# A change to a kernel

A Trainium2 kernel in raw Bass. Each change is traced through the code before it is run; then its result is given, and at the end why.

## The inputs

From the reference program:

~~~python
D_MODEL = 1024
BATCH = 1
SEQ = 1024
DEPTH = 2
CTX_LEN = 256
GRID_W = 64
N_MIXERS = 2
NA_HEADS = 16
NA_HEAD_DIM = D_MODEL // NA_HEADS
NA_WIN_ROWS = 8
NA_WIN_COLS = 16
DIFF_HEADS = 8
DIFF_HEAD_DIM = D_MODEL // (2 * DIFF_HEADS)
ROPE_THETA = 10000.0
Q_BLOCK = 128
N_EXPERTS = 16
N_GROUPS = 4
EXPERTS_PER_GROUP = N_EXPERTS // N_GROUPS
TOP_K = 2
D_EXPERT = 1024
N_MOD = 6
NORM_EPS = 1e-6
N_NA_LAYERS = (DEPTH + 1) // 2
N_DIFF_LAYERS = DEPTH // 2
kernel_name = "hybrid_natten_diffattn_grouped_moe_dit"
_drawn_inputs = setup_inputs
def setup_inputs(seed: int = 0) -> dict:
    key = jax.random.key(seed)
    ks = jax.random.split(key, 19)
    d = D_MODEL
    inv = d ** -0.5
    def normal(k, shape, std):
        return jax.random.normal(k, shape, jnp.float32) * std
    return {
        "x": normal(ks[0], (BATCH, SEQ, d), 1.0),
        "c": normal(ks[1], (BATCH, d), 1.0),
        "ctx": normal(ks[2], (BATCH, CTX_LEN, d), 1.0),
        "c_ctx": normal(ks[3], (d,), 1.0),
        "mod_w": normal(ks[4], (DEPTH, d, N_MOD * d), 0.5 * inv),
        "mod_b": normal(ks[5], (DEPTH, N_MOD * d), 0.02),
        "norm_mix": 1.0 + normal(ks[6], (DEPTH, d), 0.02),
        "norm_ffn": 1.0 + normal(ks[7], (DEPTH, d), 0.02),
        "w_qkv": normal(ks[8], (DEPTH, d, 3 * d), inv),
        "w_o": normal(ks[9], (DEPTH, d, d), inv),
        "na_rpb": normal(ks[10], (N_NA_LAYERS, NA_HEADS, 2 * NA_WIN_ROWS - 1, 2 * NA_WIN_COLS - 1), 0.1),
        "diff_lambda": normal(ks[11], (N_DIFF_LAYERS, 4, DIFF_HEAD_DIM), 0.1),
        "diff_subln": 1.0 + normal(ks[12], (N_DIFF_LAYERS, 2 * DIFF_HEAD_DIM), 0.02),
        "router_w": normal(ks[13], (d, N_EXPERTS), inv),
        "router_b": normal(ks[14], (N_EXPERTS,), 0.01),
        "expert_w_gate": normal(ks[15], (DEPTH, N_EXPERTS, d, D_EXPERT), inv),
        "expert_w_up": normal(ks[16], (DEPTH, N_EXPERTS, d, D_EXPERT), inv),
        "expert_w_down": normal(ks[17], (DEPTH, N_EXPERTS, D_EXPERT, d), D_EXPERT ** -0.5),
        "final_norm": 1.0 + normal(ks[18], (d,), 0.02),
    }
def setup_inputs(seed=0):
    import zlib
    import numpy as np
    out = dict(_drawn_inputs(seed))
    spreads = {}
    factors = {'norm_mix': 3.398, 'na_rpb': 4.908, 'diff_subln': 8.0, 'final_norm': 2.908}
    for name, (base, spread) in spreads.items():
        noise = np.random.default_rng([zlib.crc32(name.encode()), seed]).standard_normal(out[name].shape)
        drawn = base * np.exp(spread * noise) if base else spread * noise
        out[name] = jnp.asarray(drawn.astype(out[name].dtype))
    for name, factor in factors.items():
        out[name] = (out[name] * factor).astype(out[name].dtype)
    return out
~~~

## The kernel

This version passes the check below. Parts that the changes do not touch are left out, as marked.

~~~python
import math
from contextlib import ExitStack
from dataclasses import dataclass
import concourse.bass as bass
import numpy as np
from concourse import mybir
F32 = mybir.dt.float32
I32 = mybir.dt.int32
ACT = mybir.ActivationFunctionType
ALU = mybir.AluOpType
AX = mybir.AxisListType
P = 128
D = 1024
KD = D // P
SEQ, CTX = 1024, 256
LT, CT = SEQ // P, CTX // P
NT = LT + CT
NTOK = SEQ + CTX
GRID_W = 64
HALF = 512
# ... lines 21 to 24 left out
HD = 64
SCALE = HD ** -0.5
# ... lines 27 to 30 left out
NEAR = 3 * P
# ... lines 32 to 40 left out
RANKS = (tuple(range(FIXED)), (0, 12, 1, 13, 2, 14, 3, 4, 9, 5, 10, 6, 11, 7, 8))
BEHIND = FIXED - FIRST[1]
ITEMS = tuple(tuple(r[n] for n in o) for r, o in zip(ROOMS, RANKS))
BLOCKS0 = tuple([sum(-(-m // P) for m in r[:n]) for n in range(NE)] for r in ITEMS)
SLOT0 = tuple([n * P for n in b] for b in BLOCKS0)
RESTS = tuple(2 * TILES[l] * P // REST[l] + NE for l in range(2))
SLOTS = tuple(SLOT0[l][FIXED] + (RESTS[l] + 1) * P for l in range(2))
NBLOCKS = tuple(n // P for n in SLOTS)
# ... lines 49 to 78 left out
    both = rows[:, None, :, None] & cols.reshape(P, 3, 1, BLOCK_W)
# ... lines 80 to 122 left out
def build(nc, a):
# ... lines 124 to 145 left out
    with top:
# ... lines 147 to 154 left out
        ps = top.enter_context(nc.psum_tensor("ps", [P, 8 * HALF], F32))
        bank = lambda n, c0=0, c1=HALF: ps[:, n * HALF + c0:n * HALF + c1]
# ... lines 157 to 165 left out
        def unit_rows(eng, tile, l, u, done, store):
            for q in range(4):
                flat = slice(u * UNIT + q * HALF, u * UNIT + (q + 1) * HALF)
# ... lines 169 to 242 left out
        def project_chunk(dst, hT, wq, kind, c0, w):
            for k in range(KD):
                m = nc.tensor.matmul(dst, wq[:, 0 if kind == "q" else 1, k, :], hT[:, k, c0:c0 + w],
# ... lines 246 to 251 left out
        def mix_norm(l, source, hT, wq, w_in):
            T = NT
            with ExitStack() as c:
# ... lines 255 to 267 left out
                col = lambda t: slice(t * P, (t + 1) * P)
                tbank = lambda t: 3 + 2 * (t % 2)
                step_range = range(T + 5)
                at = lambda u, lag: 0 <= u - lag < T
# ... lines 272 to 288 left out
                def _(pe):
# ... lines 290 to 302 left out
                    for u in step_range:
                        if at(u, L_TR):
# ... lines 305 to 312 left out
                def _(act):
                    for u in step_range:
                        if at(u, L_SQ):
# ... lines 316 to 318 left out
                            if source is None:
                                for n, (t0, t1) in enumerate(loads):
# ... lines 321 to 325 left out
                        if at(u, L_EV):
# ... lines 327 to 336 left out
                def _(dve):
                    for u in step_range:
                        if source == "combine" and at(u, 0):
# ... lines 340 to 344 left out
                        if at(u, L_SC):
# ... lines 346 to 350 left out
                        if at(u, L_EV) and on_act(u - L_EV) == 1:
# ... lines 352 to 358 left out
                def _(pool):
# ... lines 360 to 367 left out
                    for u in step_range:
                        if at(u, L_RS):
# ... lines 370 to 377 left out
        def ffn_norm(l, rw, oT, wo, wo_in, wq, s_st):
# ... lines 379 to 382 left out
            with ExitStack() as c:
# ... lines 384 to 410 left out
                col = lambda t: slice((t % 2) * P, (t % 2 + 1) * P)
# ... lines 412 to 414 left out
                low, high = slice(0, HALF), slice(HALF, D)
# ... lines 416 to 418 left out
                def _(sp):
                    for v in range(streams):
                        for n, r in enumerate((4, 3)):
# ... lines 422 to 426 left out
                    for v in range(streams):
                        for n, r in enumerate((4, 3)):
# ... lines 429 to 720 left out
        def neighbourhood(hT, oT, wo_in, wq, w_in):
            with ExitStack() as c:
                qT = sb(c, "na_qT", [P, 2, NTOK])
                kT = sb(c, "na_kT", [P, 2, NTOK])
# ... lines 725 to 733 left out
                T_INT, T_EDGE, T_ALL = 0, NEAR + CTX, 2 * (NEAR + CTX)
# ... lines 735 to 743 left out
                scaled = [n for n, (l, u) in enumerate(UNITS) if u != 1]
# ... lines 745 to 750 left out
                s_mm, s_qk, s_v, s_S, s_pre, s_max, s_exp, s_rl, s_nm, s_T, s_pT, s_o, s_oT, s_raw, s_tab = (
# ... lines 752 to 759 left out
                lo, hi = slice(0, HALF), slice(HALF, SEQ)
# ... lines 761 to 765 left out
                N_INT, N_LAT = 6, LT
                chunks = (("q", 0, 512), ("q", 512, 512), ("q", 1024, 256), ("k", 0, 512), ("k", 512, 512), ("k", 1024, 256),
                          ("v", 0, 4), ("v", 4, 4), ("v", 8, 2))
                NM, NQK = len(chunks), 6
# ... lines 770 to 773 left out
                def table(i):
                    t = order[i]
                    at = T_INT if i < N_INT else T_EDGE + P if t == 0 else T_EDGE - CTX if t == LT - 1 else T_INT + NEAR
                    return slice(at, at + len(near_keys(t)) * P)
# ... lines 778 to 788 left out
                NR = r0[-1]
                S = lambda h, c0, c1: ps[:, h * 2 * HALF + c0:h * 2 * HALF + c1]
# ... lines 791 to 793 left out
                half = lambda h: slice(h * HD, (h + 1) * HD)
# ... lines 795 to 872 left out
                def _(pool):
# ... lines 874 to 879 left out
                    def tables(g, first):
                        pool.wait_ge(s_raw, (g + 1) * 96)
                        if not first:
                            pool.wait_ge(s_pre, g * 2 * NS - 2 * (NS - N_INT))
# ... lines 884 to 887 left out
                        if not first:
                            pool.wait_ge(s_pre, g * 2 * NS - 2 * (NS - N_LAT))
# ... lines 890 to 925 left out
                def _(pe):
                    def some(b, z, ks):
                        kind, c0, w = z
                        for k in ks:
                            m = nc.tensor.matmul(bank(b, 0, w), wq[:, 0 if kind == "q" else 1, k, :], hT[:, k, c0:c0 + w],
                                                 start=k == 0, stop=k == KD - 1)
                        return m
                    def tiles(b, z, which):
                        kind, c0, w = z
                        for t in which:
                            for k in range(KD):
                                m = nc.tensor.matmul(bank(b, t * P, (t + 1) * P), hT[:, k, (c0 + t) * P:(c0 + t + 1) * P],
                                                     wq[:, 2, k, :], start=k == 0, stop=k == KD - 1)
                        return m
                    def project(g, n):
                        kind, c0, w = chunks[n]
                        if n % 3 == 0:
                            pe.wait_ge(w_in["qkv".index(kind)], (g + 1) * 16)
                        if n == 0:
                            pe.wait_ge(s_v, g * 3)
                        elif n <= NQK:
                            pe.wait_ge(s_qk, g * NQK + n)
                        else:
                            pe.wait_ge(s_v, g * 3 + n - NQK)
# ... lines 950 to 954 left out
                    def product(g, n):
                        d = 7 * (g - STR0) + 1
                        if n == 0:
                            pe.wait_ge(s_v, g * 3)
# ... lines 959 to 982 left out
                    def context(g):
                        pe.wait_ge(s_td, 7 * (g - STR0) + 8)
                        for j in range(2):
                            for k in range(KD):
                                m = nc.tensor.matmul(bank(PROJ, j * CTX, (j + 1) * CTX), wq[:, j, k, :], hT[:, k, SEQ:NTOK], start=k == 0, stop=k == KD - 1)
                        m.then_inc(s_pr, 1)
                    def value_chunk(g, n):
# ... lines 990 to 992 left out
                        else:
                            pe.wait_ge(s_v, g * 3 + n)
                        z = chunks[NQK + n]
                        tiles(PROJ, z, range(z[2])).then_inc(s_vm, 1)
                    def scores(g, par, i, summed=False):
# ... lines 998 to 1003 left out
                        pe.wait_ge(s_pre, g * 2 * NS + 2 * i)
                        ps_ = parts(i)
                        for n, (c0, k0, w) in enumerate(ps_):
                            for h in range(2):
                                m = nc.tensor.matmul(S(h, c0, c0 + w), qT[half(h), par, t * P:(t + 1) * P], kT[half(h), par, k0:k0 + w],
                                                     start=True, stop=True)
                                if n == len(ps_) - 1:
                                    m.then_inc(s_S, 1)
                    def transposes(g, i, first=False):
# ... lines 1013 to 1018 left out
                        if n > 4:
                            if not first or i:
# ... lines 1021 to 1024 left out
                    def values(g, par, i, first):
                        if i == 0:
                            pe.wait_ge(s_v, g * 3 + 3)
                        pe.wait_ge(s_pT, g * NR + r0[i + 1])
                        if not first or i:
                            pe.wait_ge(s_oT, g * NS + i)
                        ks = near_keys(order[i])
                        for n, k in enumerate(ks):
# ... lines 1033 to 1036 left out
                    def modulate(g, i):
                        p = g * NS + i
                        pe.wait_ge(s_pT, g * NR + r0[i + 1] + 1)
# ... lines 1040 to 1045 left out
                    def group(g, par, first=False, last=False, mod=False):
                        for i in range(NS):
                            values(g, par, i, first)
# ... lines 1049 to 1082 left out
                    for n in range(len(EARLY), LATE):
                        kind, c0, w = ahead[n]
# ... lines 1085 to 1093 left out
                    group(0, 0, first=True, mod=True)
# ... lines 1095 to 1103 left out
                def _(dve):
                    def take_values(g, par, n, b, z=None):
                        kind, t0, w = z or chunks[n]
                        dve.wait_ge(s_mm, g * NM + n + 1)
                        nc.vector.tensor_copy(V[:, par, t0:t0 + w, :], bank(b, 0, w * P).rearrange("p (t n) -> p t n", n=P)).then_inc(s_v, 1)
                    def summed(g, par, i):
# ... lines 1110 to 1113 left out
                        if i == 0:
                            dve.wait_ge(s_ta, 3 * (g - STR0) + 1)
                            v.tensor_tensor(qT[:, par, lo], u_sum, bank(PROJ), ALU.add).then_inc(s_td, 1)
# ... lines 1117 to 1121 left out
                        elif i == 3:
                            dve.wait_ge(s_td, d + 3)
                            v.tensor_tensor(qT[:, par, hi], w_sum, bank(PROJ), ALU.add).then_inc(s_td, 1)
                        elif i == 4:
                            v.tensor_tensor(kT[:, par, hi], w_sum, bank(PROJ), ALU.add).then_inc(s_td, 1)
                            v.tensor_tensor(u_sum, u_sum, bank(PROJ), ALU.add).then_inc(s_td, 1)
                        elif i == 5:
                            dve.wait_ge(s_td, d + 6)
                            v.tensor_tensor(kT[:, par, lo], u_sum, bank(PROJ), ALU.add).then_inc(s_td, 1)
                        elif i > 6:
                            kind, t0, w = chunks[NQK + i - 7]
                            dve.wait_ge(s_vm, 3 * (g - STR0) + i - 6)
                            v.tensor_copy(V[:, par, t0:t0 + w, :], bank(PROJ, 0, w * P).rearrange("p (t n) -> p t n", n=P)).then_inc(s_v, 1)
                    def biased(g, i):
# ... lines 1136 to 1140 left out
                        for h in range(2):
                            dve.wait_ge(s_S, g * 2 * NS + 2 * i + h + 1)
                            nc.vector.tensor_tensor_reduce(out=pb[:, i % 2, h, 0:w], in0=S(h, 0, w), in1=tb[:, h, table(i)], scale=1.0, scalar=NEG,
                                                           op0=ALU.add, op1=ALU.max, accum_out=mx[:, h:h + 1]).then_inc(s_pre, 1)
                        dve.wait_ge(s_pre, g * 2 * NS + 2 * i + 2)
# ... lines 1146 to 1156 left out
                    def add_piece(p):
# ... lines 1158 to 1164 left out
                        if p % 4 == 3 and n in scaled:
# ... lines 1166 to 1168 left out
                            half = slice(2 * QUART, P) if UNITS[n][1] == 0 else slice(0, 2 * QUART)
# ... lines 1170 to 1195 left out
                def _(act):
                    def take(par, z, b):
                        kind, c0, w = z
                        if kind == "q":
                            nc.scalar.activation(qT[:, par, c0:c0 + w], bank(b, 0, w), ACT.Copy, scale=SCALE).then_inc(s_qk, 1)
                        else:
                            nc.scalar.activation(kT[:, par, c0:c0 + w], bank(b, 0, w), ACT.Copy).then_inc(s_qk, 1)
# ... lines 1203 to 1208 left out
                    def take_probs(g, i):
                        n = min(len(near_keys(order[i])), 4)
                        for h in range(2):
                            act.wait_ge(s_T, g * NR + r0[i] + h + 1)
                            nc.scalar.activation(pT[:, h, 0:n * P], PT(h)[:, 0:n * P], ACT.Copy).then_inc(s_pT, 1)
                        if rounds(i) > 2:
                            act.wait_ge(s_T, g * NR + r0[i] + 3)
                            nc.scalar.activation(pT[:, :, 4 * P:5 * P], FIFTH, ACT.Copy).then_inc(s_pT, 1)
# ... lines 1217 to 1220 left out
                    def take_context(g, par):
                        act.wait_ge(s_pr, 8 * (g - STR0) + 8)
                        nc.scalar.activation(qT[:, par, SEQ:NTOK], bank(PROJ, 0, CTX), ACT.Copy).then_inc(s_ta, 1)
                        nc.scalar.activation(kT[:, par, SEQ:NTOK], bank(PROJ, CTX, 2 * CTX), ACT.Copy).then_inc(s_ta, 1)
# ... lines 1225 to 1255 left out
        def differential(hT, oT, wo_in, wq, w_in):
            with ExitStack() as c:
                qT = sb(c, "df_qT", [P, 2, SEQ])
                kT = sb(c, "df_kT", [P, 2, NTOK])
# ... lines 1260 to 1266 left out
                spare = (kT[:, 0, :], V[:, 0, :, :].rearrange("p t n -> p (t n)"))
                third = trig[:, :, :].rearrange("p a n -> p (a n)")[:, 0:NTOK]
                closing = lambda g: isinstance(g, int) and g == GROUPS - 1
                def maps(g, t):
                    if not closing(g):
                        return pr
                    return (pr[0], spare[0], third)[t % 3], (pr[1], spare[1])[t % 2]
                zero = sb(c, "df_zero", [P, 1])
                mx = sb(c, "df_max", [P, 2, 2, 3])
                nmx = sb(c, "df_negmax", [P, 2, 2])
                ls = sb(c, "df_sum", [P, 2, 2])
                rl = sb(c, "df_suminv", [P, 2, 2])
                cf = sb(c, "df_weight", [P, 1])
                lam = sb(c, "lam", [P, 4, HD])
                lamt = sb(c, "lamt", [P, 2, HD])
                lams = sb(c, "lams", [P, 6])
                gsub = sb(c, "gsub", [P, 1])
                oraw = sb(c, "df_out", [P, 2, P])
                osq = sb(c, "df_square", [P, P])
                oss = sb(c, "df_sumsq", [P, 3])
                osb = sb(c, "df_normed", [P, 2, P])
                s_mm, s_qk, s_v, s_S, s_pre, s_max, s_exp, s_T, s_pT, s_o, s_cf, s_dif, s_on, s_osb, s_oTp, s_oT, s_sin, s_cos, s_rot, s_lin, s_lam, s_zero = (
                    sem(c, n) for n in ("df_projected", "df_qk_taken", "df_v_taken", "df_scores", "df_scores_taken", "df_max", "df_exp",
                                        "df_transposed", "df_probsT_ready", "df_pv", "df_weight_steps", "df_combined", "df_norm_steps",
                                        "df_out_ready", "df_outT_psum", "df_outT", "df_sin", "df_cos", "df_rotated",
                                        "df_consts_in", "lambda_steps", "df_zero_set"))
                s_rop = [sem(c, f"df_partner_in{n}") for n in range(2)]
                s_own = sem(c, "df_first_partner")
                block = c.enter_context(nc.Block())
                chunks = [*EARLY, ("k", 1024, 256), ("v", 1, 3), ("v", 4, 3), ("v", 7, 3)]
                NM, NQK, NROT, NC = len(chunks), 5, 4, 6
                NV = 4
                SIDE = 2 * P
                ahead = (*EARLY, ("k", 1024, 256), ("v", 0, 4), ("v", 8, 2), ("v", 4, 4))
                ahead_bank = (*EARLY_BANK, 3, 4, 5, 6)
                LATE = len(ahead) - 1
# ... lines 1303 to 1309 stand in the diff
                O = bank(6, 0, P)
                OT = bank(4, 2 * P, 3 * P)
                cols = lambda r: slice(chunks[r][1], chunks[r][1] + HALF)
                partnered = lambda g, r: 64 * (g * (NROT // 2) + r // 2 - 1)
                @block.sync
                def _(sp):
                    sp.dma_start(trig[:, :, :], a["trig"].rearrange("p (a n) -> p a n", a=2)).then_inc(s_lin, 16)
                    sp.dma_start(lam[:, :, :], a["diff_lambda"][0].rearrange("a d -> (a d)").partition_broadcast(P)
                                 .rearrange("p (a d) -> p a d", a=4)).then_inc(s_lin, 16)
                    sp.dma_start(gsub[:, :], a["diff_subln"][0].rearrange("(p a) -> p a", a=1)).then_inc(s_lin, 16)
                    src = a["w_qkv"][1].rearrange("(k p) n -> p k n", p=P)
                    def partner(g, r):
                        sp.wait_ge(s_qk, g * NQK + r + 1)
                        sp.wait_ge(s_sin, g * NROT + r - 1)
                        for q in range(4):
                            sp.dma_start(other[q * QUART:(q + 1) * QUART, r % 2, :], rq[(q ^ 1) * QUART:((q ^ 1) + 1) * QUART, r % 2, :]).then_inc(s_rop[r % 2], 16)
                    def load_weights(g, j):
                        sp.wait_ge(s_mm, (g - 1) * NM + (max(len(EARLY), 3) if g == 1 and j == 0 else (3, NQK, NM)[j]))
                        sp.dma_start(wq[:, j], src[:, :, g * P + j * D:(g + 1) * P + j * D]).then_inc(w_in[j], 16)
                    for j in range(3):
                        load_weights(1, j)
                    for g in range(1, GROUPS):
                        for r in range(NROT):
                            partner(g, r)
                            if r == 2 and g + 1 < GROUPS:
                                load_weights(g + 1, 0)
                        for j in (1, 2):
                            if g + 1 < GROUPS:
                                load_weights(g + 1, j)
                    sp.wait_ge(s_mm, GROUPS * NM)
                    load_output_weights(sp, 1, hT, wo_in)
                @block.gpsimd
                def _(pool):
                    nc.gpsimd.memset(zero[:, :], 0.0).then_inc(s_zero, 1)
                    pool.wait_ge(s_lin, 48)
                    def cosine(g, r, first=False):
                        if first:
# ... lines 1347 to 1350 left out
                    def power(g, t):
                        pool.wait_ge(s_on, g * 4 * LT + 4 * t + 3)
                        nc.gpsimd.tensor_tensor(oss[:, 2:3], oss[:, 1:2], con[:, C_HALF:C_HALF + 1], ALU.pow).then_inc(s_on, 1)
# ... lines 1354 to 1358 left out
                    for r in range(NROT):
                        cosine(0, r, first=True)
# ... lines 1361 to 1364 left out
                def _(pe):
                    def some(b, z, ks):
                        kind, c0, w = z
                        for k in ks:
                            m = nc.tensor.matmul(bank(b, 0, w), wq[:, 0 if kind == "q" else 1, k, :], hT[:, k, c0:c0 + w],
                                                 start=k == 0, stop=k == KD - 1)
                        return m
                    def tiles(b, z, which):
                        kind, c0, w = z
                        for t in which:
                            for k in range(KD):
                                m = nc.tensor.matmul(bank(b, t * P, (t + 1) * P), hT[:, k, (c0 + t) * P:(c0 + t + 1) * P],
                                                     wq[:, 2, k, :], start=k == 0, stop=k == KD - 1)
                        return m
                    def first_values():
                        for k in range(KD):
                            m = nc.tensor.matmul(bank(PROJ, SIDE, SIDE + P), hT[:, k, 0:P], wq[:, 2, k, :], start=k == 0, stop=k == KD - 1)
                        return m
                    def project(g, n, part):
                        kind, c0, w = chunks[n]
                        if part == 0:
                            if n in (0, 1):
                                pe.wait_ge(w_in["qkv".index(kind)], (g + 1) * 16)
                            if n == 0:
                                pe.wait_ge(s_v, g * NV)
                            elif n < NQK:
                                pe.wait_ge(s_qk, g * NQK + n)
                            else:
                                pe.wait_ge(s_qk, g * NQK + NQK)
                                pe.wait_ge(s_v, g * NV + n - NQK + 1)
                        if kind == "v":
                            m = tiles(PROJ, chunks[n], range(2) if part == 0 else range(2, w))
                        elif n == NROT:
                            if part == 0:
                                m = some(PROJ, chunks[n], range(KD))
                            else:
                                pe.wait_ge(w_in[2], (g + 1) * 16)
                                m = first_values()
                        else:
                            m = some(PROJ, chunks[n], range(KD // 2) if part == 0 else range(KD // 2, KD))
                        if part:
                            m.then_inc(s_mm, 1)
                    def own_partner(r):
# ... lines 1408 to 1425 stand in the diff
                        i0, i1 = rounds[r]
# ... lines 1427 to 1434 stand in the diff
                            mm = nc.tensor.matmul(O, pT[:, i * P:(i + 1) * P], V[:, par, i, :], start=i == 0, stop=i == NT - 1)
                        mm.then_inc(s_o, 1)
                    def out_transpose(g, t):
                        pe.wait_ge(s_osb, g * LT + t + 1)
                        nc.tensor.transpose(OT, osb[:, t % 2, :], ident).then_inc(s_oTp, 1)
                    def group(g, par, first=False, last=False):
                        for t in range(LT):
                            final = last and t == LT - 1
                            nxt = (g, par, t + 1) if t + 1 < LT else (g + 1, 1 - par, 0)
                            if t == LT - 1 and not last:
                                pe.wait_ge(s_rot, g * NROT + 2 * NROT)
                                pe.wait_ge(s_qk, g * NQK + 2 * NQK)
                            if not final:
                                scores(*nxt, (0, 1, 2))
                            pe.wait_ge(s_pT, (g * LT + t) * NR + 1)
                            if t:
                                out_transpose(g, t - 1)
                            elif not first:
                                out_transpose(g - 1, LT - 1)
                            transposes(g, t, 2)
                            if not last:
                                project(g + 1, t, 0)
                            if t == 0:
                                pe.wait_ge(s_v, g * NV + NV)
                            pv(g, par, t, first)
                            if not last:
                                project(g + 1, t, 1)
                            if not final:
                                if t or not first:
                                    pe.wait_ge(s_oT, g * LT + t)
                                transposes(nxt[0], nxt[2], 0)
                                transposes(nxt[0], nxt[2], 1)
                    def last_group(g, par):
                        for t in range(LT):
                            if t == 0:
                                scores(g, par, 1, (0, 1))
                            else:
                                if t + 2 < LT:
                                    scores(g, par, t + 2, (0, 1), deep=True)
                                transposes(g, t, 0)
                                transposes(g, t, 1)
                            pe.wait_ge(s_pT, (g * LT + t) * NR + 1)
                            if t:
                                out_transpose(g, t - 1)
                            else:
                                out_transpose(g - 1, LT - 1)
                            transposes(g, t, 2)
                            if t == 0:
                                scores(g, par, 1, (2,))
                                scores(g, par, 2, (0, 1), deep=True)
# ... lines 1485 to 1491 stand in the diff
                                pe.wait_ge(s_oT, g * LT + t)
                    pe.sem_inc(s_mm, len(EARLY))
                    some(ahead_bank[4], ahead[4], range(KD)).then_inc(s_mm, 1)
                    for r in range(2):
                        own_partner(r)
                    pe.wait_ge(w_in[2], 16)
                    tiles(ahead_bank[5], ahead[5], range(4)).then_inc(s_mm, 1)
                    for r in range(2, NROT):
                        own_partner(r)
                    tiles(ahead_bank[6], ahead[6], range(2)).then_inc(s_mm, 1)
                    pe.wait_ge(s_rot, NROT)
                    pe.wait_ge(s_qk, NQK)
                    scores(0, 0, 0, (0, 1, 2))
                    tiles(ahead_bank[LATE], ahead[LATE], range(4)).then_inc(s_mm, 1)
                    pe.wait_ge(s_v, NV - 1)
                    transposes(0, 0, 0)
                    transposes(0, 0, 1)
                    group(0, 0, first=True)
                    group(1, 1)
                    with pe.Fori(1, GROUPS // 2 - 1) as gg:
                        for par in range(2):
                            group(gg * 2 + par, par)
                    group(GROUPS - 2, 0)
                    last_group(GROUPS - 1, 1)
                    pe.wait_ge(s_oT, GROUPS * LT - 1)
                    out_transpose(GROUPS - 1, LT - 1)
                @block.scalar
                def _(act):
                    act.wait_ge(s_lam, 2)
                    nc.scalar.activation(lams[:, 2:4], lams[:, 0:2], ACT.Exp).then_inc(s_lam, 1)
                    def take(g, par, n, b):
                        kind, c0, w = chunks[n]
# ... lines 1524 to 1528 left out
                        else:
                            dst = kT[:, par, c0:c0 + w]
# ... lines 1531 to 1536 left out
                    def take_probs(g, t, r):
                        i0, i1 = rounds[r]
                        act.wait_ge(s_T, (g * LT + t) * NR + r + 1)
                        nc.scalar.activation(pT[:, i0 * P:i1 * P], bank(TB(r), 0, (i1 - i0) * P), ACT.Copy).then_inc(s_pT, 1)
# ... lines 1541 to 1544 left out
                    def group(g, par, first=False, last=False):
                        for t in range(LT):
# ... lines 1547 to 1549 left out
                            elif not first:
# ... lines 1551 to 1572 left out
                    group(0, 0, first=True)
# ... lines 1574 to 1581 left out
                def _(dve):
                    dve.sem_inc(s_v, NV - (NM - NQK))
                    dve.wait_ge(s_lin, 48)
                    for n in range(2):
                        nc.vector.tensor_tensor_reduce(out=lamt[:, n, :], in0=lam[:, 2 * n, :], in1=lam[:, 2 * n + 1, :],
                                                       scale=1.0, scalar=0.0, op0=ALU.mult, op1=ALU.add,
                                                       accum_out=lams[:, n:n + 1]).then_inc(s_lam, 1)
                    dve.wait_ge(s_lam, 3)
                    nc.vector.tensor_tensor(lams[:, 4:5], lams[:, 2:3], lams[:, 3:4], ALU.subtract).then_inc(s_lam, 1)
                    dve.wait_ge(s_lam, 4)
                    nc.vector.tensor_scalar(lams[:, 5:6], lams[:, 4:5], LAM_INIT, -1.0, ALU.add, ALU.mult).then_inc(s_lam, 1)
                    nc.vector.tensor_scalar(gsub[:, :], gsub[:, :], 1.0 - LAM_INIT, None, ALU.mult).then_inc(s_lam, 1)
                    dve.wait_ge(s_lam, 6)
                    dve.wait_ge(s_zero, 1)
                    def take_values(g, par, n, b, z=None):
                        kind, t0, w = z or chunks[n]
                        dve.wait_ge(s_mm, g * NM + n + 1)
                        nc.vector.tensor_copy(V[:, par, t0:t0 + w, :], bank(b, 0, w * P).rearrange("p (t n) -> p t n", n=P)).then_inc(s_v, 1)
                    def take_sides(g, par):
                        dve.wait_ge(s_mm, g * NM + NQK)
                        nc.vector.tensor_copy(kT[:, par, SEQ:NTOK], bank(PROJ, 0, CTX)).then_inc(s_qk, 1)
                        nc.vector.tensor_copy(V[:, par, 0, :], bank(PROJ, SIDE, SIDE + P)).then_inc(s_v, 1)
                    def sine(g, par, r, first=False):
                        kind, c0, w = chunks[r]
                        dst = (qT if kind == "q" else kT)[:, par, cols(r)]
                        if first:
                            dve.wait_ge(s_own, r + 1)
                        else:
                            dve.wait_ge(s_rop[r % 2], partnered(g, r))
                        nc.vector.tensor_tensor(dst, bank(EARLY_BANK[r]) if first else other[:, r % 2, :], trig[:, 1, cols(r)], ALU.mult).then_inc(s_sin, 1)
                    def rotate(g, par, r):
                        kind, c0, w = chunks[r]
                        dst = (qT if kind == "q" else kT)[:, par, cols(r)]
                        dve.wait_ge(s_sin, g * NROT + r + 1)
                        dve.wait_ge(s_cos, g * NROT + r + 1)
# ... lines 1617 to 1628 stand in the diff
                        if 2 in which:
                            dve.wait_ge(s_pre, at + NC)
                            nc.vector.tensor_reduce(nmx[:, t % 2, :], mx[:, t % 2, :, :], AX.X, ALU.max, negate=True).then_inc(s_max, 1)
                    def combine(g, t):
                        n = g * LT + t
                        dve.wait_ge(s_exp, 2 * n + 2)
                        nc.vector.reciprocal(rl[:, t % 2, :], ls[:, t % 2, :]).then_inc(s_cf, 1)
                        dve.wait_ge(s_cf, 2 * n + 1)
                        nc.vector.scalar_tensor_tensor(out=cf[:, :], in0=ls[:, t % 2, 0:1], scalar=rl[:, t % 2, 1:2],
                                                       in1=lams[:, 5:6], op0=ALU.mult, op1=ALU.mult).then_inc(s_cf, 1)
                        dve.wait_ge(s_cf, 2 * n + 2)
                        nc.vector.scalar_tensor_tensor(out=maps(g, t)[0], in0=maps(g, t)[1], scalar=cf[:, 0:1], in1=maps(g, t)[0],
                                                       op0=ALU.mult, op1=ALU.add).then_inc(s_dif, 1)
                    def finish(g, t):
                        n = g * LT + t
                        dve.wait_ge(s_o, n + 1)
                        nc.vector.tensor_scalar(oraw[:, t % 2, :], O, rl[:, t % 2, 0:1], None, ALU.mult).then_inc(s_on, 1)
                        dve.wait_ge(s_on, 4 * n + 1)
                        nc.vector.tensor_tensor_reduce(out=osq[:, :], in0=oraw[:, t % 2, :], in1=oraw[:, t % 2, :], scale=1.0,
                                                       scalar=0.0, op0=ALU.mult, op1=ALU.add, accum_out=oss[:, 0:1]).then_inc(s_on, 1)
                        dve.wait_ge(s_on, 4 * n + 2)
                        nc.vector.tensor_scalar(oss[:, 1:2], oss[:, 0:1], 1.0 / P, EPS, ALU.mult, ALU.add).then_inc(s_on, 1)
                    def scale_out(g, t):
                        n = g * LT + t
                        dve.wait_ge(s_on, 4 * n + 4)
                        if n >= 2:
                            dve.wait_ge(s_oTp, n - 1)
                        nc.vector.tensor_scalar(osb[:, t % 2, :], oraw[:, t % 2, :], oss[:, 2:3], None, ALU.mult).then_inc(s_osb, 1)
                    for r in range(NROT):
                        sine(0, 0, r, first=True)
                        rotate(0, 0, r)
                    for n in range(NQK, LATE):
# ... lines 1661 to 1705 left out
        def experts(l, ring, p_in, token, gate, xg, s_xg, h_in):
            FB = D // P
            CM = ROOM_MAX
            F = FIRST[l]
            LASTB = BLOCKS0[l][FIXED - 1]
            NB = -(-CM // P)
            def fixed(j):
                if isinstance(j, Behind):
                    return F + j.k
                return j if isinstance(j, int) and j < F else None
# ... lines 1716 to 1720 left out
            final = lambda j: isinstance(j, Behind) and j.k == BEHIND - 2
            x0 = lambda j: NARROW if isinstance(j, Behind) and j.k == 0 else 0
# ... lines 1723 to 1728 left out
            def before(amounts, rest):
                total = [sum(amounts[:n]) for n in range(FIXED + 1)]
                def at(j):
                    if isinstance(j, Behind):
                        return j.n * rest + (total[F + j.k] - F * rest)
                    return total[j] if isinstance(j, int) and j <= F else j * rest + (total[F] - F * rest)
                return at
            ahead = lambda amounts, rest: [rest if n == F else m for n, m in enumerate(amounts)]
# ... lines 1737 to 1747 left out
            with ExitStack() as c:
# ... lines 1749 to 1764 left out
                quarter = lambda q: slice(q * QUART, (q + 1) * QUART)
# ... lines 1766 to 1795 left out
                sc, sel, msel, oh1, oh2, ohs, cum, pos, t16 = (r(n, W) for n in (
                    "scores", "sel", "masked", "first", "second", "chosen", "before", "pos", "t16"))
# ... lines 1798 to 1805 left out
                slotf, pastf, first = r("slotf", T * 2), r("pastf", T * 2), r("first_place", T)
# ... lines 1807 to 1830 left out
                def _(dve):
# ... lines 1832 to 1877 left out
                    ch.then(v.scalar_tensor_tensor(out=first[:, :].unsqueeze(2), in0=bank(6, 0, W).rearrange("p (t e) -> p t e", e=NE)[:, :, 0:1],
                                                   scalar=1.0, in1=chosen, op0=ALU.add, op1=ALU.mult))
                    dve.wait_ge(s_tok, 16 * (3 - l))
                    for n, (a0, a1) in enumerate(((0, T // 2), (T // 2, T))):
                        ch.then(v.tensor_tensor(at_first[:, a0:a1, :], bc(first[:, a0:a1].unsqueeze(2), [P, a1 - a0, C0]),
                                                bc(tok[:, NT + P:NT + P + C0].unsqueeze(1), [P, a1 - a0, C0]), ALU.is_equal))
                        CH_FIRST[n] = ch.n
                    for i, oh in enumerate((oh1, oh2)):
# ... lines 1886 to 1891 left out
                    for n, (r0, r1) in enumerate(blocks(0)):
# ... lines 1893 to 1906 left out
                    for dst, c0 in ((room_of, C_ROOM), (slot0, C_SLOT0)):
                        ch.then(v.tensor_tensor(c3, outer(rank[:, :]), inner(iota), ALU.is_equal))
                        ch.then(v.tensor_tensor(c3, c3, inner(con[:, c0 + l * NE:c0 + (l + 1) * NE]), ALU.mult))
# ... lines 1910 to 1932 left out
                    for i, oh in enumerate((oh1, oh2)):
# ... lines 1934 to 1950 left out
                    def marked(i):
                        ch.then(v.tensor_tensor(at_row[:, i * T:(i + 1) * T, :], bc(n2(row[:, i:i + 1, :]), [P, T, P]),
                                                bc(tok[:, NT:NT + P].unsqueeze(1), [P, T, P]), ALU.is_equal))
                        n = slice(i * T, (i + 1) * T)
# ... lines 1955 to 1993 left out
                    def mixed_rows(j):
                        for b, (r0, r1) in enumerate(blocks(j)):
# ... lines 1996 to 2000 left out
                    def gated(j, h, b, r0, r1):
                        r = r1 - r0
                        src = bank(4 + h if by_rows(j) else rowb[b])[0:r, :]
                        cols = slice(h * HALF, (h + 1) * HALF)
# ... lines 2005 to 2010 left out
                    def narrow_item(j):
                        if not isinstance(j, int):
# ... lines 2013 to 2025 left out
                        if not isinstance(j, int):
# ... lines 2027 to 2029 left out
                        for h in range(2):
                            part = slice(h * NARROW, (h + 1) * NARROW)
                            own_gate = gate[part, 1, first_block(j):first_block(j) + 1] if isinstance(j, int) else own[part, 0, :]
# ... lines 2033 to 2047 left out
                    def middle_item(j):
# ... lines 2049 to 2069 left out
                        at = slice(first_block(j), first_block(j) + 1)
                        for q in range(4):
                            nc.vector.scalar_tensor_tensor(out=yr[quarter(q), 1, 0:2 * P], in0=bank(5, 0, 2 * P)[quarter(q)], scalar=gate[quarter(q), 2, at],
                                                           in1=rows[quarter(q), 0, q * 2 * P:(q + 1) * 2 * P], op0=ALU.mult, op1=ALU.mult)
                        for h in range(2):
                            part = slice(h * NARROW, (h + 1) * NARROW)
                            nc.vector.scalar_tensor_tensor(out=yr[part, 0, 0:HALF], in0=bank(4)[part], scalar=gate[part, 1, at],
# ... lines 2077 to 2085 left out
                    def last_item(z):
# ... lines 2087 to 2101 left out
                        def gated_rows(h):
                            dve.wait_ge(s_st, OLD_ST + stored(z))
                            dve.wait_ge(s_y, z * 8 + 4 * h + 12)
                            cols = slice(h * HALF, (h + 1) * HALF)
# ... lines 2106 to 2131 left out
                        for h in range(2):
                            cols = slice(h * HALF, (h + 1) * HALF)
# ... lines 2134 to 2140 left out
                    def item(j):
# ... lines 2142 to 2149 left out
                        for b in range(FB):
                            if isinstance(j, int) and j == 0:
# ... lines 2152 to 2161 left out
                        if l == 1 and isinstance(j, int) and j == F - 1:
# ... lines 2163 to 2169 left out
                        if not isinstance(j, int) or j:
# ... lines 2171 to 2173 left out
                        for h in range(2):
# ... lines 2175 to 2178 left out
                            for b, (r0, r1) in enumerate(blocks(j)):
# ... lines 2180 to 2195 left out
                def _(sp):
# ... lines 2197 to 2207 left out
                    if l == 0:
                        for n, r in enumerate((1, 0)):
# ... lines 2210 to 2237 left out
                def gather(pool, j):
                    pool.wait_ge(s_xt, turned(j) + 4)
                    if isinstance(j, (int, Behind)):
# ... lines 2241 to 2246 left out
                    for n, (r0, r1) in enumerate(blocks(j)):
# ... lines 2248 to 2251 left out
                def _(pool):
# ... lines 2253 to 2255 left out
                    for b, (r0, r1) in enumerate(blocks(0)):
# ... lines 2257 to 2270 left out
                    if l == 1:
                        for b, (r0, r1) in enumerate(rows_of(ITEMS[l][F])):
                            at = BLOCKS0[l][F] + b
                            nc.gpsimd.indirect_dma_start(out=xg[0:r1 - r0, 1 + b, :], out_offset=None, in_=h_dram,
                                                         in_offset=bass.IndirectOffsetOnAxis(token[0:r1 - r0, at:at + 1], 0)).then_inc(s_xb, 16)
# ... lines 2276 to 2324 left out
                def _(pe):
# ... lines 2326 to 2329 left out
                    for b, (r0, r1) in enumerate(blocks(0)):
# ... lines 2331 to 2352 left out
                    def transposes(j, behind_narrow=False):
                        pe.wait_ge(s_xg, moved(j + 1))
                        if not isinstance(j, int):
                            pe.sem_inc(s_pg, 1)
                        m = per_round(j)
                        if (not isinstance(j, int) or j) and not behind_narrow:
                            pe.wait_ge(s_a, j * 8 - 1)
                        if (not isinstance(j, int) or j > 1) and not behind_narrow:
                            pe.wait_ge(s_yr, j * 2 - 2)
                        head = isinstance(j, int) and j == 0
                        for first in range(0, KD // m, 4):
                            for b, (r0, r1) in enumerate(blocks(j)):
                                for r in range(first, first + 4):
# ... lines 2366 to 2378 left out
                    def narrow_item(j):
                        side = lambda h: slice(h * NARROW, (h + 1) * NARROW)
# ... lines 2381 to 2404 left out
                    def middle_item(j):
                        m = 2 * middles(j)
                        side = lambda h: slice(h * NARROW, (h + 1) * NARROW)
# ... lines 2408 to 2452 left out
                    def behind_transposes():
                        pe.wait_ge(s_xb, 16 * len(rows_of(ITEMS[l][F])))
                        for r in range(4):
                            pe.wait_ge(s_xT, turned(F) + r + 1)
                            for b, (r0, r1) in enumerate(rows_of(ITEMS[l][F])):
# ... lines 2458 to 2489 left out
                    def item(j):
# ... lines 2491 to 2496 left out
                        for b in range(FB):
# ... lines 2498 to 2508 left out
                            if isinstance(j, int) and j == 0:
# ... lines 2510 to 2518 left out
                        if isinstance(j, int) and j == 0:
                            pe.wait_ge(s_ch, CH_END[0])
                        transposes(j + 1)
                        if l == 1 and isinstance(j, int) and j == F - 1:
                            behind_transposes()
                        def back(d):
                            pe.wait_ge(s_yT, turned_back(j) + d + 1)
                            if d == 0:
                                pe.wait_ge(s_xT, turned(j + 2))
                                if l == 1 and isinstance(j, int) and j == F - 1:
# ... lines 2529 to 2532 left out
                            for b, (r0, r1) in enumerate(blocks(j)):
# ... lines 2534 to 2537 left out
                        if not isinstance(j, int) or j:
# ... lines 2539 to 2572 left out
                def _(act):
# ... lines 2574 to 2605 left out
                    def item(j):
# ... lines 2607 to 2618 left out
                        for b, (r0, r1) in enumerate(blocks(j)):
# ... lines 2620 to 2708 left out
~~~

## The check

Each version is built for the chip and then run in the instruction-level simulator with its race detector on. The run must end, and the outputs must be finite and agree with the reference within bounds. A version can fail by a data race, a semaphore race, a deadlock, NaN or inf, wrong values, a read of memory that it has not written, or a refusal by the build. The simulator fills memory that was never written with NaN and refuses most reads of bytes that still belong to an earlier tile.

## Change 1, to the kernel above

~~~diff
--- before.py
+++ after.py
@@ -1303,7 +1303,13 @@
                 PROJ = 7
                 pieces = ((0, 512), (512, 512), (SEQ, CTX))
                 ahead_of = lambda g, t: not (isinstance(g, int) and (g == 0 and t == 0 or g == GROUPS - 1 and t))
-                S = lambda m, n, run=False: bank(5 if run and m and n == 2 else (2 * n + m) % 4, 0, pieces[n][1])
+                in_turn = tuple((m, n) for n in range(3) for m in range(2))
+                crossed = ((1, 2), (0, 0), (1, 0), (0, 1), (1, 1), (0, 2))
+                turns = lambda g, t: crossed if ahead_of(g, t) else in_turn
+                def S(m, n, run=False):
+                    if run and n == 2:
+                        return bank(6, P, 3 * P) if m else bank(5, 0, CTX)
+                    return bank((2 * n + m) % 4, 0, pieces[n][1])
                 rounds = ((0, 4), (4, 8), (8, NT))
                 NR = len(rounds)
                 TB = lambda r: 4 + r % 2
@@ -1408,18 +1414,22 @@
                         pe.wait_ge(s_qk, r + 1)
                         nc.tensor.matmul(bank(EARLY_BANK[r]), con[:, C_PERM:C_PERM + P], rq[:, r % 2, :], start=True, stop=True).then_inc(s_own, 1)
                     def scores(g, par, t, which, deep=False):
-                        for n in which:
+                        run = ahead_of(g, t)
+                        for m, n in turns(g, t):
+                            if n not in which:
+                                continue
                             c0, w = pieces[n]
-                            for m in range(2):
-                                run = ahead_of(g, t)
-                                if n == 2 and m and run:
-                                    pe.wait_ge(s_pT, (g * LT + t) * NR - 1)
-                                elif n == 2:
-                                    pe.wait_ge(s_pre, (g * LT + t) * NC + m + 1)
-                                r = slice(m * HD, (m + 1) * HD)
-                                if deep and n < 2:
-                                    pe.wait_ge(s_pre, (g * LT + t) * NC + m - (3 if n else 1))
-                                nc.tensor.matmul(S(m, n, run), qT[r, par, t * P:(t + 1) * P], kT[r, par, c0:c0 + w], start=True, stop=True).then_inc(s_S, 1)
+                            if n == 2 and run and m:
+                                if not isinstance(g, int) or g * LT + t > 1:
+                                    pe.wait_ge(s_on, (g * LT + t) * 4 - 7)
+                            elif n == 2 and run:
+                                pe.wait_ge(s_pT, (g * LT + t) * NR - 1)
+                            elif n == 2:
+                                pe.wait_ge(s_pre, (g * LT + t) * NC + m + 1)
+                            r = slice(m * HD, (m + 1) * HD)
+                            if deep and n < 2:
+                                pe.wait_ge(s_pre, (g * LT + t) * NC + m - (3 if n else 1))
+                            nc.tensor.matmul(S(m, n, run), qT[r, par, t * P:(t + 1) * P], kT[r, par, c0:c0 + w], start=True, stop=True).then_inc(s_S, 1)
                     def transposes(g, t, r):
                         if r == 0:
                             pe.wait_ge(s_dif, g * LT + t + 1)
@@ -1427,8 +1437,10 @@
                         for i in range(i0, i1):
                             mm = nc.tensor.transpose(bank(TB(r), (i - i0) * P, (i - i0 + 1) * P), maps(g, t)[0][:, i * P:(i + 1) * P], ident)
                         mm.then_inc(s_T, 1)
-                    def pv(g, par, t, first):
+                    def pv(g, par, t, first, beside=True):
                         pe.wait_ge(s_pT, (g * LT + t + 1) * NR)
+                        if beside:
+                            pe.wait_ge(s_pre, (g * LT + t + 1) * NC + 1)
                         if not first or t:
                             pe.wait_ge(s_on, (g * LT + t) * 4 - 3)
                         for i in range(NT):
@@ -1485,7 +1497,7 @@
                                 pe.wait_ge(s_v, g * NV + NV)
                             elif t + 2 < LT:
                                 scores(g, par, t + 2, (2,))
-                            pv(g, par, t, False)
+                            pv(g, par, t, False, beside=False)
                             if t == 0:
                                 scores(g, par, 2, (2,))
                             if t + 1 < LT:
@@ -1617,12 +1629,12 @@
                         nc.vector.tensor_tensor(dst, dst, rq[:, r % 2, :], ALU.add).then_inc(s_rot, 1)
                     def maxima(g, t, which=(0, 1, 2)):
                         at = (g * LT + t) * NC
-                        for n in which:
-                            c0, w = pieces[n]
-                            for m in range(2):
+                        for i, (m, n) in enumerate(turns(g, t)):
+                            if n in which:
+                                c0, w = pieces[n]
                                 if n == 2 and m == 0 and ahead_of(g, t):
                                     dve.wait_ge(s_T, (g * LT + t) * NR)
-                                dve.wait_ge(s_S, at + 2 * n + m + 1)
+                                dve.wait_ge(s_S, at + i + 1)
                                 nc.vector.tensor_tensor_reduce(out=maps(g, t)[m][:, c0:c0 + w], in0=S(m, n, ahead_of(g, t)), in1=zero[:, 0:1].to_broadcast([P, w]),
                                                                scale=1.0, scalar=NEG, op0=ALU.add, op1=ALU.max,
                                                                accum_out=mx[:, t % 2, m, n:n + 1]).then_inc(s_pre, 1)
~~~

### Trace

1. The diff, hunk by hunk.
 - Hunk 1 adds `in_turn`, `crossed` and `turns`. It also changes `S`: for ahead tiles (1,2) moves from bank 5 to bank 6 columns 128..384, and (0,2) moves from bank 0 to bank 5.
 - Hunk 2 (`scores`) walks `turns`. Ahead (1,2) waits on `s_on` unless the tile number is at most 1; ahead (0,2) waits on `s_pT`.
 - Hunk 3 (`pv`) adds a `s_pre` wait under `beside`.
 - Hunk 4 has the last group pass `beside=False`.
 - Hunk 5 (`maxima`) walks the same order and waits on `s_S` at `at + i + 1`.

2. Counts. Let tile n = g*8+t. `crossed` holds (1,2),(0,0),(1,0),(0,1),(1,1),(0,2): six distinct pairs, so NC=6 holds. PE and DVE share the order, so the i-th `s_S` increment belongs to the pair that DVE reads. Tile 0 and tiles 1..7 of the closing group use `in_turn`, where i = 2n+m gives the old values. This closes for full calls. The DVE group body is left out, so whether it splits `which` cannot be seen. PE always issues all three pieces of an ahead tile.

3. Does (1,2) overwrite an O still being read? O is bank 6 columns 0..128. When `scores` runs for tile n, the last issued `pv` is tile n-2. `finish(n-2)` reads O and increments `s_on` to 4(n-2)+1 = 4n-7. The wait is `(g * LT + t) * 4 - 7`: 1 for n=2, 25 for n=8, 217 for n=56. These are exact. A symbolic g always waits. Tile 1 has no earlier O.

4. Does `pv(n-1)` write bank 6 under a DVE read of (1,2)? The added wait is `s_pre >= n*6+1`, which is 7 for pv(0). The first increment of tile n is (1,2), the bank 6 read. For group GROUPS-2 the final next tile is (GROUPS-1, 0), where `ahead_of` is true, so the value also names (1,2). Closed.

5. Accumulation bits. Both users of bank 6 start with `start=True`, which clears the bits of the whole bank. The scores matmul comes before the whole ten-matmul `pv` loop in queue order, never inside it. By the Trainium skill's PSUM page only bits are cleared, not data. Closed.

6. Bank 5 for (0,2). Round 1 transposes of tile n-1 use TB(1)=5, and ACT frees them at `s_pT` = 3(n-1)+2 = 3n-1, the value waited for. The next round 1 transposes follow `s_dif` for n+1 maps, hence after all six maxima. Closed.

7. Maps. The (1,2) maximum writes pr[1] columns 1024..1280. Its last reader is combine(n-1). PE waited on `s_dif` n in `transposes(n-1, 0)` before issuing scores(n), so `s_S` carries that order. The (0,0) and (0,1) writes follow transposes rounds 0 and 1, which precede the scores on PE. The (0,2) write keeps `s_T >= 3n`. Closed.

8. Cycle between PE and DVE? (1,2) needs finish(n-2). The passing version already needs scale_out(n-2) for `out_transpose(n-2)`, which precedes `transposes(n-1, 2)`, awaited by the (0,2) maximum of tile n. So with a full maxima call, finish(n-2) already comes earlier on DVE. The new `s_pre` wait of pv(n-1) needs a maximum that does not need pv(n-1). No cycle shows.

9. Closing group. Tile 1 scores follow `transposes(7,0,0)`, which waited for combine of tile 56, so banks 0..3 are read. `deep` starts with tile 2, whose predecessor is `in_turn`: at-1, at, at-3 and at-2 still name the reads of banks 0,1,2,3. pv of tile 56 without `beside` is safe since its own (1,2) maximum precedes its `s_dif`. Closed.

10. Who else uses bank 6 before tile 1? `ahead_bank = (*EARLY_BANK, 3, 4, 5, 6)` and LATE = 7, so `tiles(ahead_bank[LATE], ahead[LATE], range(4))` fills all 512 columns of bank 6 with V blocks 4..7. That comes after `scores(0,0,0)`, with a DVE copy out as reader.

11. What orders that copy before the new write? DVE seeds `s_v` with 4-3=1. The copies of entries 5 and 6 bring it to 3, and the LATE copy brings it to 4. PE then executes `pe.wait_ge(s_v, NV - 1)`, value 3, covering only banks 4 and 5. Next come two transposes rounds and `group(0, 0, first=True)`, whose first act is `scores(0,0,1,(0,1,2))`. Its first pair is (1,2) into bank 6, columns 128..384. For n=1, `g * LT + t > 1` is false, so no wait is emitted. A wait for 4 stands later, at `if t == 0: pe.wait_ge(s_v, g * NV + NV)`, in front of pv. Before the change that was the first reuse of bank 6, so it was enough.

12. Could another edge close it? Only `s_dif >= 1` in `transposes(0, 0, 0)` remains. It helps only if DVE issues the LATE copy before combine(0). That order lies in left-out lines. The printed `NV - 1` leaves the LATE copy out of the requirement, which fits a copy placed after the combine: PE runs the LATE matmuls before it can transpose, so combining first costs nothing. If so, PE writes bank 6 while DVE may still read V from it. The PSUM page also makes such a meeting in one bank and quadrant a collision.

13. Weighing. Steady-state waits (3, 4, 6, 7) and counts (2, 9) hold; no deadlock is visible. The one open place is tile 1 against the LATE V copy in bank 6, where no printed semaphore wait orders the copy before the score matmul. The forecast is a race report there on the first tile, with a real chance of passing if the hidden DVE order puts the copy before combine(0).

Verdict before the run: it fails with a data race (chance of passing: 47 in 100).

### Result

The version failed with a data race.

~~~text
PsumBankConflict: PSUM bank conflict (core 0): DVE READ(ps) and the earlier PE WRITE(ps) both use PSUM bank 6, partitions 0-31, and nothing orders them: the earlier instruction is PE instruction #6848 and engine DVE is only synchronized with PE instructions through #6839.
Prior Instruction I-13393 :  PE Matmult out=[dt.float32@ps_set+3200:[[4096, 128], [1, 256]]] in=[dt.float32@df_kT_set+164864:[[2560, 64], [1, 256]], dt.float32@df_qT_set+131200:[[2048, 64], [1, 128]]] start_tensor_calc=True stop_tensor_calc=True tile_size=(64, 128) tile_position=(64, 0)  update:S[df_scores]++1
Current Instruction I-17193 : DVE TensorCopy wait:S[df_projected]>=8 out=[dt.float32@df_V_set+512:[[2560, 128], [1, 512]]] in=[dt.float32@ps_set+3072:[[4096, 128], [1, 512]]]  update:S[df_v_taken]++1
~~~

## Trying a fix

Steps 11 and 12 found this. PE #6848, `ps_set+3200`, is the tile 1 score (1,2) in bank 6; the DVE copy from `ps_set+3072`, waiting `df_projected` >= 8, is the LATE copy. PE needs `s_v` at `NV` before that score, so the wait goes before `group(0, 0, first=True)`.

~~~diff
--- before.py
+++ after.py
@@ -1519,4 +1519,5 @@
                     transposes(0, 0, 0)
                     transposes(0, 0, 1)
+                    pe.wait_ge(s_v, NV)
                     group(0, 0, first=True)
                     group(1, 1)
~~~

`s_v` reaches 4 only with the LATE copy, so the score follows that read. DVE had observed PE only through #6839 at the copy, so the copy precedes any tile 1 maximum and cannot depend on the held score; no deadlock shows. Group 1 increments `s_v` only after later projections. The residual risk is a split `maxima` call in left-out lines, where `s_pre` counts could name the wrong read, or a hidden bank 6 user. Chance of passing: 77 in 100.

The patched version passed the check.

The run confirms the edge from the LATE copy to the tile 1 score, and that the left-out DVE lines hold no split `maxima` call or second bank 6 user that this check catches; the patched version was not run on a chip. The patch cures the fault. It also holds back the PE work between the tile 1 scores and `project`, namely `transposes(g, t, 2)`, until that copy is done. No other printed place needs mending.

## Why change 1 failed

The rule, from code, message and the Trainium skill's PSUM page: a PE write that reuses a bank, in the same quadrants, must be ordered by semaphores behind the other engine's read of it, directly or through a chain of waits. Before the change, (1,2) used bank 5, and bank 6 was first reused by `pv`, behind `pe.wait_ge(s_v, g * NV + NV)`, value 4. A chip could be harmed too: scores can replace V blocks 5 and 6, or the two engines collide.

The trace in hindsight. The forecast was right. Steps 10 and 11 decided it. Step 5 is false in "Both users of bank 6": there are three, the LATE value tiles included, as step 10 then shows; its finding on accumulation bits stands. These numbers recount correctly: 1, 25 and 217 in step 3, 7 in step 4, `at-1`, `at`, `at-3`, `at-2` in step 9.

Step 12 guessed the hidden DVE order of the copy and `combine(0)`. The result settles that nothing orders the copy before the score matmul. Steps 2 and 8 left open whether `maxima` is called in full; the passing patched version settles for the simulator that the counts agree and no cycle arises.

To carry over. When a change moves a PSUM write to another bank or issues it earlier, list every previous user of that bank, start-up fills included, and check, for the first trip as well as the later ones, that the last read of another engine is ordered before the new write by a wait or a chain of waits.
